# A change to a kernel

A Trainium2 kernel in raw Bass. Each change is traced through the code before it is run; then its result is given, and at the end why.

## The inputs

From the reference program:

~~~python
D_MODEL = 1024
BATCH = 1
SEQ = 256
DEPTH = 2
N_MIXERS = 2
CONV_WIDTH = 3
MLA_HEADS = 8
Q_LORA = 384
KV_LORA = 256
QK_NOPE = 128
QK_ROPE = 64
QK_HEAD = QK_NOPE + QK_ROPE
V_HEAD = 128
ROPE_THETA = 10000.0
ATTN_BLOCK = 128
PEER_HEADS = 8
PEER_KEYS = 128
PEER_EXPERTS = PEER_KEYS * PEER_KEYS
PEER_DKEY = 256
PEER_HALF = PEER_DKEY // 2
PEER_TOPK = 16
PEER_CHUNK = 128
NORM_EPS = 1e-6
kernel_name = "hybrid_shortconv_mla_peer_adaln"
_drawn_inputs = setup_inputs
def setup_inputs(seed: int = 0) -> dict:
    key = jax.random.key(seed)
    ks = jax.random.split(key, 24)
    f32 = jnp.float32
    n_conv = (DEPTH + N_MIXERS - 1) // N_MIXERS
    n_mla = DEPTH // N_MIXERS
    D = D_MODEL
    def nrm(k, shape, std):
        return jax.random.normal(k, shape, f32) * std
    def gain(k, shape):
        return 1.0 + 0.02 * jax.random.normal(k, shape, f32)
    x = jax.random.normal(ks[0], (BATCH, SEQ, D), f32)
    c = jax.random.normal(ks[1], (BATCH, D), f32)
    positions = jnp.broadcast_to(jnp.arange(SEQ, dtype=jnp.int32)[None, :], (BATCH, SEQ))
    return {
        "x": x,
        "c": c,
        "positions": positions,
        "tok_norm": gain(ks[2], (DEPTH, D)),
        "ch_norm": gain(ks[3], (DEPTH, D)),
        "ada_w": nrm(ks[4], (DEPTH, D, 6 * D), 0.5 * D ** -0.5),
        "ada_b": nrm(ks[5], (DEPTH, 6 * D), 0.02),
        "conv_in_w": nrm(ks[6], (n_conv, D, 3 * D), D ** -0.5),
        "conv_w": nrm(ks[7], (n_conv, CONV_WIDTH, D), CONV_WIDTH ** -0.5),
        "conv_out_w": nrm(ks[8], (n_conv, D, D), D ** -0.5),
        "mla_in_w": nrm(ks[9], (n_mla, D, Q_LORA + KV_LORA + QK_ROPE), D ** -0.5),
        "q_a_norm": gain(ks[10], (n_mla, Q_LORA)),
        "kv_a_norm": gain(ks[11], (n_mla, KV_LORA)),
        "q_b_w": nrm(ks[12], (n_mla, Q_LORA, MLA_HEADS * QK_HEAD), Q_LORA ** -0.5),
        "kv_b_w": nrm(ks[13], (n_mla, KV_LORA, MLA_HEADS * (QK_NOPE + V_HEAD)), KV_LORA ** -0.5),
        "q_norm": gain(ks[14], (n_mla, QK_HEAD)),
        "k_norm": gain(ks[15], (n_mla, QK_HEAD)),
        "mla_out_w": nrm(ks[16], (n_mla, MLA_HEADS * V_HEAD, D), (MLA_HEADS * V_HEAD) ** -0.5),
        "peer_q_w": nrm(ks[17], (DEPTH, D, PEER_HEADS * PEER_DKEY), D ** -0.5),
        "peer_subkeys": nrm(ks[18], (DEPTH, PEER_HEADS, 2, PEER_KEYS, PEER_HALF), PEER_HALF ** -0.5),
        "peer_u": nrm(ks[19], (DEPTH, PEER_EXPERTS, D), D ** -0.5),
        "peer_v": nrm(ks[20], (DEPTH, PEER_EXPERTS, D), 0.5),
    }
def setup_inputs(seed=0):
    import zlib
    import numpy as np
    out = dict(_drawn_inputs(seed))
    spreads = {}
    factors = {'tok_norm': 3.017,
     'ch_norm': 19.67,
     'q_a_norm': 8.0,
     'kv_a_norm': 8.0,
     'q_norm': 8.0,
     'k_norm': 8.0}
    for name, (base, spread) in spreads.items():
        noise = np.random.default_rng([zlib.crc32(name.encode()), seed]).standard_normal(out[name].shape)
        drawn = base * np.exp(spread * noise) if base else spread * noise
        out[name] = __import__('jax').numpy.asarray(drawn.astype(out[name].dtype))
    for name, factor in factors.items():
        out[name] = (out[name] * factor).astype(out[name].dtype)
    return out
~~~

## The kernel

This version passes the check below. Parts that the changes do not touch are left out, as marked.

~~~python
from contextlib import ExitStack
import numpy as np
import concourse.bass as bass
from concourse import mybir
F32 = mybir.dt.float32
F32R = mybir.dt.float32r
BF16 = mybir.dt.bfloat16
F16 = mybir.dt.float16
U32 = mybir.dt.uint32
I32 = mybir.dt.int32
ALU = mybir.AluOpType
ACT = mybir.ActivationFunctionType
AX = mybir.AxisListType
P = 128
D = 1024
KB = D // P
T = 256
TT = T // P
HEADS = 8
Q_LORA, KV_LORA, ROPE, NOPE, VH = 384, 256, 64, 128, 128
HALF_ROPE = ROPE // 2
QB, KVB = Q_LORA // P, KV_LORA // P
KEYS, TOPK = 128, 16
PAIRS = 2 * HEADS
SEL = HEADS * TOPK
EPS = 1e-6
QK_HEAD = NOPE + ROPE
RAW = 4
HI, LO = 4, 2
HI_LEAD = HI - 1
ADA = 4
ADA_FIRST = 40
QUART = KEYS // 4
AHEAD = QUART
GT = 16
DUP = 4
SEARCH = [p for h in range(0, HEADS, 2) for p in [("q", 2 * h + i) for i in range(4)] + [("u", h // 2)]]
EARLY = HEADS // 2
POOL_AHEAD = 3
TURN = (9, 13)
SCATTER = 15
FIRST = KEYS // 8
def groups_after(j):
    n = AHEAD - EARLY - SCATTER
    return range((j - SCATTER) * FIRST // n, (j - SCATTER + 1) * FIRST // n)
QUAD = 4
CANDS = 64
CAND_ROWS = ((0, 0, 1, 16), (16, 1, 3, 8), (40, 4, 4, 4), (56, 8, 8, 1))
G_SCALE = 2.0 ** 14
NEG = -3.0e38
C_ID, C_ONE, C_MASK = 0, 128, 256
C_HEAD = 640
C_GROUP = C_HEAD + 15
C_FIRST = C_GROUP + 12
C_SPREAD = C_FIRST + 8
C_FREQ = C_SPREAD + 2 * P
C_N = C_FREQ + 1
V_TOK, V_CH, V_ADAB, V_CONV, V_QA, V_KVA, V_QN, V_KN = 0, 16, 32, 128, 152, 155, 157, 160
V_N = 164
STAGES = [("conv_in", 24), ("conv_out", 8), ("sel0", 20), ("ahead0", 28), ("mix0", 192), ("last0", 32),
# ... lines 61 to 71 left out
WIDTHS = {BASE["q_b"] + _j: 2 * Q_LORA for _j in range(6)} | {BASE["k_b"] + _j: 2 * KV_LORA for _j in range(4)}
TWO_PI = 2.0 * np.pi
# ... lines 74 to 76 left out
ROUND = 12582912.0
def program(nc, xT_in, c_in, pos_in, vec_in, con_in, ada_in, pan_in, key_in, iota_in, u_in, v_in, out):
    ctx = ExitStack()
    with ctx:
        def sb(name, shape, dt=F32):
            return ctx.enter_context(nc.sbuf_tensor(name, shape, dt))
        def sem(name):
            return ctx.enter_context(nc.semaphore(name))
# ... lines 85 to 87 left out
        eps = sb("eps", [P, 1])
        crow = sb("crow", [P, D])
# ... lines 90 to 119 left out
        rms = ring_g[:, 4096:4608]
        rstd = ring_g[:, 4608:5120]
# ... lines 122 to 125 left out
        ada = arena[:, 10240:10240 + ADA * D].rearrange("p (a d) -> p a d", d=D)
        sq = arena[:, 0:2048]
# ... lines 128 to 170 left out
        banks = lambda b, n: ctx.enter_context(nc.psum_tensor(f"bank{b}", [P, n * 512], F32))
# ... lines 172 to 174 left out
        PAN = ps[0:2]
        STAT = ps[2]
        SC = ps[3:5]
        TR = ps[5:7]
        OV = ps[7]
        YB = ps[2:6]
        GB = ps[6:8]
        BC = [ps[b] for b in (0, 1, 3, 4, 5, 6)]
        silu_c = pair[:]
# ... lines 184 to 187 left out
        ident = con[:, C_ID:C_ID + P]
        ones = con[:, C_ONE:C_ONE + P]
# ... lines 190 to 196 left out
        hi_done = sem("panel_hi_ready")
        lo_done = sem("panel_lo_ready")
        pan_done = sem("panel_multiplied")
        evac = {n: sem(f"evacuated_{n}") for n, _ in STAGES}
        ada_landed = [sem(f"ada_landed{i}") for i in range(ADA)]
        ada_used = sem("ada_rows_used")
        ada1_landed = sem("ada1_landed")
        ada1_used = sem("ada1_used")
        ada_seen = sem("ada_slot_seen_free")
        s_silu = sem("silu_c_ready")
        s_c = sem("c_landed")
        rstd0 = sem("first_rstd_ready")
        by_rstd = sem("x_by_rstd_ready")
        gains0 = sem("first_gains_ready")
        by_gain = sem("x_by_gain_ready")
        x_ready = sem("x_ready")
        sq_ready = sem("squares_ready")
        sum_ready = sem("square_sums_ready")
        rms_ready = sem("rms_ready")
        sq_block = sem("block_squares_ready")
        sq_summed = sem("square_blocks_summed")
        scaled = sem("x_scaled")
        norm_hi = sem("normalised_hi_ready")
        norm_ready = sem("normalised_split")
        f32_ready = sem("activations_f32_ready")
# ... lines 222 to 272 left out
        def ring(stage, j, unroll=0, it=0):
            i = BASE[stage] + j
            step = unroll // RAW * 16
            return i % RAW, i % LO, it * step + 16 * (i // RAW + 1), it * unroll + (i + 1)
        @block.sync
        def _(sp):
            def load(src, index, stage, j, unroll=0, it=0, width=D):
                slot, _, _, n = ring(stage, j, unroll, it)
                sp.wait_ge(lo_done, n)
                sp.dma_start(raw[:, slot, 0:width], src[bass.ds(index, 1), :, 0:width].rearrange("o p n -> p (o n)")
                             ).then_inc(landed[slot], 16)
            def load_panel(stage, j, unroll=0, it=0, width=D):
                load(pan_in, it * unroll + (DENSE[stage] + j), stage, j, unroll, it, width)
            def load_ada(n, row, slot):
                sp.wait_ge(ada_used, n + 1)
                sp.dma_start(ada[:, slot, :], ada_in[bass.ds(row, 1)].rearrange("o p n -> p (o n)")
                             ).then_inc(ada_landed[slot], 16)
            def load_experts(l):
                k0 = KEYS * l
# ... lines 292 to 297 left out
                    for j in range(4):
                        load(u_in, it * 4 + (k0 + EARLY + j), f"ahead{l}", j, 4, it)
                for q in range(3):
                    with sp.Fori(0, 8) as it:
                        for e in range(4):
                            v = k0 + q * QUART + e
                            load(u_in, it * 4 + (v + AHEAD), f"mix{l}", 64 * q + 2 * e, 8, it)
                            load(v_in, it * 4 + v, f"mix{l}", 64 * q + 2 * e + 1, 8, it)
                with sp.Fori(0, 8) as it:
                    for j in range(4):
                        load(v_in, it * 4 + (k0 + 3 * QUART + j), f"last{l}", j, 4, it)
            sp.dma_start(crow[:], c_in.partition_broadcast(P)).then_inc(s_c, 16)
            for j in range(2):
                load_ada(j, KB + j, j)
            sp.dma_start(xT[:], xT_in).then_inc(s_const, 16)
            for j in range(2, ADA):
                load_ada(j, KB + j, j)
            sp.dma_start(con[:, 0:C_MASK], con_in[:, 0:C_MASK]).then_inc(s_const, 16)
            sp.dma_start(vec[:], vec_in).then_inc(s_const, 16)
            for j in range(ADA, KB):
                load_ada(j, KB + j, j % ADA)
            for j in range(2):
                load_panel("conv_in", j)
            for j in range(KB):
                load_ada(KB + j, j, j % ADA)
            for j in range(2, RAW):
                load_panel("conv_in", j)
            with sp.Fori(0, 2) as it:
                for b in range(4):
                    for j in range(3):
                        load_ada(it * 12 + (16 + 3 * b + j), it * 12 + (16 + 3 * b + j), (3 * b + j) % ADA)
                    for j in range(3):
                        load_panel("conv_in", 3 * b + j + RAW, 12, it)
            for j in range(4):
                load_panel("conv_out", RAW + j)
            sp.dma_start(keys, key_in[0]).then_inc(s_key, 16)
            load_experts(0)
            for j in range(RAW):
                load_panel("mla_in", j)
            sp.wait_ge(x_ready, 2)
            sp.dma_start(posi, pos_in.partition_broadcast(P)).then_inc(s_pos, 16)
            for j in range(RAW, 7):
                load_panel("mla_in", j)
# ... lines 341 to 356 left out
        def _(pe):
            def product(bank, slots, col0, kb, act0, acts=norm_act):
                for k in range(kb):
                    w = slice(col0 + k * P, col0 + (k + 1) * P)
                    pe.matmul(bank, w_hi[:, slots[0], w], acts[0][act0 + k], start=(k == 0), stop=False)
                    pe.matmul(bank, w_hi[:, slots[0], w], acts[1][act0 + k], start=False, stop=False)
                    last = pe.matmul(bank, w_lo[:, slots[1], w], acts[0][act0 + k], start=False, stop=(k == kb - 1))
                return last
            def wait_panel(stage, j, unroll=0, it=0):
                slots = wait_split(stage, j, unroll, it)
                pe.wait_ge(evac[stage], it * unroll + (j + 1))
                return slots
            def first_pair(hi, lo, count, slots, acts=norm_act):
                for half, p in [(half, p) for half in range(2) for p in range(2)]:
                    s = slots[p]
                    for k in range(half * KB // 2, (half + 1) * KB // 2):
                        if p == 0:
                            pe.wait_ge(hi, count + k + 1)
                        w = slice(k * P, (k + 1) * P)
                        pe.matmul(PAN[p][:, 0:T], w_hi[:, s[0], w], acts[0][k], start=(k == 0), stop=False)
                        pe.matmul(PAN[p][:, 0:T], w_lo[:, s[1], w], acts[0][k], start=False, stop=False)
                for p, s in enumerate(slots):
                    for k in range(KB):
                        if p == 0:
                            pe.wait_ge(lo, count + k + 1)
                        w = slice(k * P, (k + 1) * P)
                        mm = pe.matmul(PAN[p][:, 0:T], w_hi[:, s[0], w], acts[1][k], start=False, stop=(k == KB - 1))
                    mm.then_inc(pan_done, 1)
            def full_panel(stage, j, unroll=0, it=0, acts=norm_act):
                slots = wait_panel(stage, j, unroll, it)
                product(PAN[j % 2][:, 0:T], slots, 0, KB, 0, acts).then_inc(pan_done, 1)
            def square_sums(n):
                for t in range(TT):
                    pe.wait_ge(sq_ready, n - 1 + t + 1)
                    for k in range(KB):
                        mm = pe.matmul(STAT[:, t * P:(t + 1) * P], ones, sq[:, t * D + k * P:t * D + (k + 1) * P],
                                       start=(k == 0), stop=(k == KB - 1))
                mm.then_inc(sum_ready, 1)
            def block_square_sum(n):
                pe.wait_ge(sq_summed, n // 2)
                pe.matmul(STAT[:, 0:T], ones, sq_sum, start=True, stop=False)
                pe.wait_ge(sq_block, KB * n // 2)
                pe.matmul(STAT[:, 0:T], ones, sq[:, (KB - 1) * T:KB * T], start=False, stop=True).then_inc(sum_ready, 1)
            def wait_split(stage, j, unroll, it):
                slot, lo_slot, _, n = ring(stage, j, unroll, it)
                pe.wait_ge(lo_done, n + RAW)
                return slot, lo_slot
            def wait_u(l, stage, j, unroll, it, nth):
                slots = wait_split(stage, j, unroll, it)
                pe.wait_ge(pan_read[l], nth)
                return slots
            def u_panel(l, stage, j, unroll, it, nth, bank):
                product(bank[:, 0:T], wait_u(l, stage, j, unroll, it, nth), 0, KB, 0).then_inc(pan_done, 1)
            def v_panel(stage, j, unroll, it, par, e):
                slots = wait_split(stage, j, unroll, it)
                for t in range(TT):
                    a = slice(e * T + t * P, e * T + (t + 1) * P)
                    for wt, parts in ((wt_hi, (0, 1)), (wt_lo, (0,))):
                        for v in parts:
                            for n in range(2):
                                mm = pe.matmul(YB[2 * t + n][:], wt[:, par, a], (w_hi, w_lo)[v][:, slots[v], n * 512:(n + 1) * 512],
                                               start=False, stop=False, skip_group_check=True)
                mm.then_inc(pan_done, 1)
            def scatter_side(l, par, count):
                pe.wait_ge(hot_ready, count)
                pe.wait_ge(g_read, count + 1)
                hb = hot_b[:, par, :].rearrange("p (t b) -> p t b", t=GT)
                hg = hot_g[:, par, :].rearrange("p (t a) -> p t a", t=GT)
                for t in range(GT):
                    o = t % (GT // 2) * 2 * QUART
                    mm = pe.matmul(GB[t // (GT // 2)][:, o:o + 2 * QUART], hb[:, t, :], hg[:, t, :], start=True,
                                   stop=True)
                mm.then_inc(g_done, 1)
            def scatter(l, par, count):
                pe.wait_ge(hot_ready, count)
                pe.wait_ge(g_read, count)
                hb = hot_b[:, par, :].rearrange("p (t b) -> p t b", t=GT)
                hg = hot_g[:, par, :].rearrange("p (t x a) -> p t x a", x=2, t=GT)
                for t in range(GT):
                    for x in range(2):
                        mm = pe.matmul(GB[par][:, t * QUART:(t + 1) * QUART], hb[:, t, :], hg[:, t, x, :],
                                       start=(x == 0), stop=(x == 1))
                mm.then_inc(g_done, 1)
# ... lines 440 to 442 left out
                def scores(i, h, p):
                    pe.wait_ge(pan_read[l], i + 3)
                    pe.wait_ge(sc_used, 16 * l + 2 * h + p + 1)
                    for t in range(TT):
                        mm = pe.matmul(SC[p][:, t * P:(t + 1) * P], q_sb[:, p, t * P:(t + 1) * P],
                                       keys[:, (2 * h + p) * KEYS:(2 * h + p + 1) * KEYS], start=True, stop=True)
                    mm.then_inc(sc_done, 1)
# ... lines 450 to 456 left out
                def turn(t):
                    pe.wait_ge(dec_done, TT * l + t + 1)
                    for n, src in enumerate((eab[:, (2 * t) * SEL:(2 * t + 1) * SEL],
                                             eab[:, (2 * t + 1) * SEL:(2 * t + 2) * SEL], gate[:, t, :])):
                        mm = pe.transpose(GB[t][:, n * P:(n + 1) * P], src, ident)
                    mm.then_inc(idx_done, 1)
# ... lines 463 to 494 left out
            def latent_sums(bank, n, k0, blocks):
                pe.wait_ge(lat_sq, n)
                for k in range(blocks):
                    mm = pe.matmul(bank[:, 0:T], ones, sqn[:, (k0 + k) * T:(k0 + k + 1) * T],
                                   start=(k == 0), stop=(k == blocks - 1))
                mm.then_inc(lat_sum, 1)
            def head_sums(bank, n, nope, rope):
                pe.wait_ge(head_sq, n)
                for h in range(HEADS):
                    pe.matmul(bank[0:HEADS, 0:T], con[:, C_HEAD + 7 - h:C_HEAD + 15 - h], nope[:, h * T:(h + 1) * T],
                              start=(h == 0), stop=False)
                for i, (src, c) in enumerate(rope):
                    mm = pe.matmul(bank[0:HEADS, 0:T], con[:, c:c + HEADS], src, start=False,
                                   stop=(i == len(rope) - 1))
                mm.then_inc(head_sum, 1)
            def attention():
# ... lines 511 to 533 left out
                for n, bank in enumerate((SC[0], SC[1], TR[0], TR[1])):
                    for k in range(KVB):
# ... lines 536 to 539 left out
                        mm = pe.matmul(bank[:], act_hi[:, a], w_lo[:, lo_slots[k], w], start=False, stop=(k == KVB - 1))
                mm.then_inc(pan_done, 2)
                head_sums(STAT, 2, sqk, [(sqkr[:, x * T:(x + 1) * T], C_FIRST) for x in range(2)])
                for i in range(10):
# ... lines 544 to 551 left out
                    for e in range(2):
# ... lines 553 to 557 left out
                        mm = pe.matmul(BC[i % len(BC)][:, e * T:(e + 1) * T], w, r, start=True, stop=True)
                    mm.then_inc(bc_done, 1)
                pe.wait_ge(qz_ready, 1)
                pe.wait_ge(qk_ready, 1)
                for i in range(HEADS + 3):
                    if i < HEADS:
# ... lines 564 to 566 left out
                        for t, (c0, c1) in enumerate(((0, P), (P, 3 * P))):
# ... lines 568 to 570 left out
                            for x in range(2):
                                z0 = (2 * h + x) * T + t * P
                                k0 = (2 * x + h // 4) * T
                                mm = pe.matmul(o, qz[:, z0:z0 + P], rot[:, k0:k0 + n], start=False, stop=(x == 1))
                        mm.then_inc(s_done, 1)
                    if 2 <= i <= HEADS + 1:
                        h = i - 2
# ... lines 578 to 580 left out
                        for b in range(3):
                            mm = pe.transpose(TR[h % 2][:, b * P:(b + 1) * P], s_sb[:, h % 3, b * P:(b + 1) * P], ident)
                        mm.then_inc(p_tr, 1)
                    if i >= 3:
                        h = i - 3
# ... lines 586 to 589 left out
                        v0, v1 = vv[:, h * VH:(h + 1) * VH], vv[:, D + h * VH:D + (h + 1) * VH]
                        pe.matmul(o[:, 0:P], v0, pT[:, h % 2, 0:P], start=True, stop=True)
                        pe.matmul(o[:, P:2 * P], v0, pT[:, h % 2, P:2 * P], start=True, stop=False)
                        pe.matmul(o[:, P:2 * P], v1, pT[:, h % 2, 2 * P:3 * P], start=False, stop=True
                                  ).then_inc(o_done, 1)
                pe.wait_ge(o_copied, HEADS)
                with pe.Fori(0, 2) as it:
                    for j in range(4):
                        full_panel("mla_out", j, 4, it)
            pe.sem_inc(pan_done, HI)
            pe.sem_inc(g_done, 2)
            pe.wait_ge(s_const, 48)
            square_sums(1)
            first_pair(norm_hi, norm_ready, 0, [wait_panel("conv_in", p) for p in range(2)])
            for j in range(2, 24):
                full_panel("conv_in", j)
            first_pair(conv_hi, conv_split, 0, [wait_panel("conv_out", p) for p in range(2)], conv_act)
            for j in range(2, 8):
                full_panel("conv_out", j, acts=conv_act)
            peer(0)
            attention()
            peer(1)
        @block.scalar
        def _(act):
            def split_hi(stage, j, unroll=0, it=0):
                slot, _, count, n = ring(stage, j, unroll, it)
                width = D if unroll else WIDTHS.get(BASE[stage] + j, D)
                act.wait_ge(landed[slot], count)
                act.wait_ge(pan_done, n)
                nc.scalar.copy(w_hi[:, slot, 0:width], raw[:, slot, 0:width]).then_inc(hi_done, 1)
            def split_act(n, c0, width):
                act.wait_ge(f32_ready, n)
                nc.scalar.copy(act_hi[:, c0:c0 + width], lat[:, c0:c0 + width]).then_inc(act_hi_ready, 1)
            def warm(func):
                nc.scalar.activation(warm_to[:], eps[:], func)
            def squares(t):
                by_block = lambda a, w: a.rearrange("p (k t) -> p k t", t=w)
                nc.scalar.activation(by_block(sq[:, t * D:(t + 1) * D], P), by_block(xT[:], T)[:, :, t * P:(t + 1) * P],
                                     ACT.Square).then_inc(sq_ready, 1)
            def rms_of(n):
                act.wait_ge(sum_ready, n)
                nc.scalar.activation(rms[:, 0:T], STAT[:, 0:T], ACT.Sqrt, bias=eps[:], scale=1.0 / D
                                     ).then_inc(rms_ready, 1)
            def normalise(n, l, s0):
                for k in range(KB):
                    act.wait_ge(scaled, KB * (n - 1) + k + 1)
                    c = l * 48 + s0 * KB + k
                    nc.scalar.activation(act_hi[:, k * T:(k + 1) * T], act32[:, k * T:(k + 1) * T],
                                         ACT.Identity, bias=mod[:, c:c + 1]).then_inc(norm_hi, 1)
            def conv_high(k):
                act.wait_ge(conv_gated, k + 1 if k < KB // 2 else KB)
                if k >= KB // 2 + 2:
                    act.wait_ge(conv_split, k - 1)
                nc.scalar.copy(conv_act[0][k], conv_ps[k]).then_inc(conv_hi, 1)
            def residual_panels(stage, after):
                warm(ACT.Sqrt)
                for i in range(KB):
                    act.wait_ge(evac[stage], i + 3)
                    c = slice(i * T, (i + 1) * T)
                    nc.scalar.activation(sq[:, c], xT[:, c], ACT.Square).then_inc(sq_block, 1)
                    split_hi(*((stage, i + HI_LEAD) if i + HI_LEAD < KB else (after, i + HI_LEAD - KB)))
            def gelu(l, stage, j, unroll, it, bank, slot):
                act.wait_ge(pan_done, ring(stage, j, unroll, it)[3] + HI)
                nc.scalar.activation(ring_g[:, bass.ds(slot * T, T)], bank[:, 0:T], ACT.Gelu).then_inc(pan_read[l], 1)
            def copy_gates(quarter, par, count, token0):
                act.wait_ge(g_done, count + 2)
                g = arena[:, quarter % 2 * QUART * T:(quarter % 2 + 1) * QUART * T].rearrange("p (a t) -> p a t", t=T)
                nc.scalar.copy(g[:, :, bass.ds(token0, GT)], GB[par][:].rearrange("p (t a) -> p a t", a=QUART)
                               ).then_inc(g_read, 1)
            def copy_first(quarter, count, token0):
                act.wait_ge(g_done, count + 2)
                g = arena[:, quarter % 2 * QUART * T:(quarter % 2 + 1) * QUART * T].rearrange("p (a t) -> p a t", t=T)
                for n in range(2):
                    i = nc.scalar.copy(g[:, :, bass.ds(token0 + n * (GT // 2), GT // 2)],
                                       GB[n][:].rearrange("p (t x a) -> p x a t", x=2, a=QUART)[:, 0])
                i.then_inc(g_first, 1)
            def split_weighted(par, count):
                act.wait_ge(w_mul, count)
                nc.scalar.copy(wt_hi[:, par, :], w32[:]).then_inc(wt_hi_ready, 1)
            def peer(l):
                rms_of(2 * l + 2)
# ... lines 671 to 673 left out
                for i, (kind, n) in enumerate(SEARCH):
                    split_hi(f"sel{l}", i + HI_LEAD)
                    if kind == "q":
                        act.wait_ge(pan_done, ring(f"sel{l}", i)[3] + HI)
                        nc.scalar.copy(q_sb[:, n % 2, :], PAN[i % 2][:, 0:T]).then_inc(pan_read[l], 1)
                    else:
                        gelu(l, f"sel{l}", i, 0, 0, PAN[i % 2], n)
                def turned(t):
                    act.wait_ge(idx_done, TT * l + t + 1)
                    nc.scalar.mul(g32_t[:, t * P:(t + 1) * P], GB[t][:, 2 * P:3 * P], G_SCALE
                                  ).then_inc(gate_copied, 1)
                    for n, to in enumerate((ia_t, ib_t)):
                        i = nc.scalar.copy(to[:, t * P * DUP:(t + 1) * P * DUP].rearrange("p (t r) -> p t r", r=DUP),
                                           GB[t][:, n * P:(n + 1) * P].unsqueeze(2).broadcast_to([P, P, DUP]))
                    i.then_inc(idx_copied, 1)
# ... lines 689 to 712 left out
                def last_body(it, end):
                    for s in range(2):
                        if not (end and s and l):
                            split_hi(f"last{l}", 2 * s + HI_LEAD, 4, it)
                        if not (end and s):
                            split_weighted(1 - s, it * 2 + (64 * l + 48 + s + 2))
                        if not (end and l):
                            split_hi(f"last{l}", 2 * s + 1 + HI_LEAD, 4, it)
                with act.Fori(0, 7) as it:
                    last_body(it, False)
                last_body(7, True)
                act.wait_ge(pan_done, ring(f"last{l}", 31)[3] + HI)
                for n in range(2):
                    i = nc.scalar.mul(yrow[:, n * 512:(n + 1) * 512], YB[n][:], 1.0 / G_SCALE)
                i.then_inc(y0_copied, 1)
                if l == 0:
                    warm(ACT.Sqrt)
                    for t in range(TT):
                        act.wait_ge(yt_added, 2 * t + 2)
                        squares(t)
            act.sem_inc(g_read, 2)
            act.wait_ge(s_c, 16)
            nc.scalar.activation(crow[:], crow[:], ACT.Silu).then_inc(s_silu, 1)
            act.wait_ge(s_silu, 1)
            nc.scalar.copy(silu_c, crow[:]).then_inc(s_silu, 1)
            act.wait_ge(s_const, 48)
            for t in range(TT):
                squares(t)
            act.wait_ge(s_eps, 1)
            warm(ACT.Sqrt)
            rms_of(1)
            for j in range(2):
                split_hi("conv_in", j)
            act.wait_ge(by_rstd, 1)
            act.wait_ge(gains0, 1)
            for k in range(KB):
                c = slice(k * T, (k + 1) * T)
                nc.scalar.activation(act32[:, c], act32[:, c], ACT.Copy, scale=gain[:, k:k + 1]).then_inc(by_gain, 1)
            act.wait_ge(by_gain, KB)
            normalise(1, 0, 0)
            split_hi("conv_in", 2)
            for it in range(2):
                for b in range(4):
                    for j in range(3):
                        split_hi("conv_in", 12 * it + 3 * b + j + HI_LEAD)
                    if it == 0:
                        conv_high(b)
            act.wait_ge(pan_done, ring("conv_in", 23)[3] + HI)
            for k in range(KB // 2, KB):
                conv_high(k)
# ... lines 763 to 799 left out
            for i, bank in enumerate((OV, STAT)):
                act.wait_ge(head_sum, i + 1)
                nc.scalar.activation(rms[0:HEADS, i * T:(i + 1) * T], bank[0:HEADS, 0:T], ACT.Sqrt,
                                     bias=eps[0:HEADS], scale=1.0 / QK_HEAD).then_inc(head_rms, 1)
            warm(ACT.Exp)
            split_hi("v_b", 1 + HI_LEAD)
# ... lines 806 to 812 left out
            for i in range(HEADS + 3):
                if 2 <= i <= HEADS + 1:
                    act.wait_ge(p_tr, i - 1)
                    nc.scalar.copy(pT[:, i % 2, :], TR[i % 2][:, 0:384]).then_inc(p_copied, 1)
                if i < HEADS:
                    act.wait_ge(s_masked, i + 1)
# ... lines 819 to 823 left out
                if i >= 3:
                    h = i - 3
                    act.wait_ge(o_done, h + 1)
                    nc.scalar.copy(act_hi[:, h * T:(h + 1) * T], (OV, STAT)[h % 2][:, 0:T]).then_inc(o_hi, 1)
            residual_panels("mla_out", "sel1")
            peer(1)
        @block.gpsimd
        def _(pool):
            def split_lo(stage, j, unroll=0, it=0):
                slot, lo_slot, _, n = ring(stage, j, unroll, it)
                width = D if unroll else WIDTHS.get(BASE[stage] + j, D)
                pool.wait_ge(hi_done, n)
                pool.wait_ge(pan_done, n + HI - LO)
                pool.tensor_tensor(w_lo[:, lo_slot, 0:width], raw[:, slot, 0:width],
                                   w_hi[:, slot, 0:width].bitcast(F32), ALU.subtract).then_inc(lo_done, 1)
            def select_panels(l):
                with pool.Fori(0, 5) as it:
                    for j in range(4):
                        split_lo(f"sel{l}", j, 4, it)
                for j in range(POOL_AHEAD):
                    split_lo(f"ahead{l}", j)
            split_lo("conv_in", 0)
            pool.wait_ge(s_const, 48)
            pool.wait_ge(rstd0, 1)
            pool.tensor_tensor(act32.rearrange("p (k t) -> p k t", t=T), xT[:].rearrange("p (k t) -> p k t", t=T),
                               rstd[:, 0:T].unsqueeze(1).broadcast_to([P, KB, T]), ALU.mult).then_inc(by_rstd, 1)
            for j in range(1, 24):
                split_lo("conv_in", j)
            with pool.Fori(0, 2) as it:
                for j in range(4):
                    split_lo("conv_out", j, 4, it)
            select_panels(0)
            with pool.Fori(0, 96 - ADA_FIRST) as it:
                pool.wait_ge(ada1_used, it + 1)
                pool.sem_inc(ada_seen, 1)
                pool.dma_start(ada1[:], ada_in[bass.ds(it + ADA_FIRST, 1)].rearrange("o p n -> p (o n)")
                               ).then_inc(ada1_landed, 16)
            pool.wait_ge(lo_done, ring("mla_in", 0)[3] + RAW)
            for j in range(1, 7):
                split_lo("mla_in", j)
# ... lines 864 to 871 left out
        def _(dve):
            def split_lo(stage, j, unroll=0, it=0):
                slot, lo_slot, _, n = ring(stage, j, unroll, it)
                width = D if unroll else WIDTHS.get(BASE[stage] + j, D)
                dve.wait_ge(hi_done, n)
                dve.wait_ge(pan_done, n + HI - LO)
                dve.tensor_tensor(w_lo[:, lo_slot, 0:width], raw[:, slot, 0:width], w_hi[:, slot, 0:width].bitcast(F32),
                                  ALU.subtract).then_inc(lo_done, 1)
            def split_act(n, c0, width):
                dve.wait_ge(act_hi_ready, n)
                dve.tensor_tensor(act_lo[:, c0:c0 + width], lat[:, c0:c0 + width],
                                  act_hi[:, c0:c0 + width].bitcast(F32), ALU.subtract).then_inc(act_ready, 1)
            def wait_product(stage, j, unroll=0, it=0):
                dve.wait_ge(pan_done, ring(stage, j, unroll, it)[3] + HI)
            def mod_col(l, s):
                return l * 48 + s * KB
            def modulation(col, n, sums=ada_sum):
                dve.drain()
                dve.tensor_tensor(mod[:, bass.ds(col, n)], sums[:, 0:n], vec[:, bass.ds(col + V_ADAB, n)], ALU.add)
                dve.drain()
            def ada_row(row, step, it, j, by=silu_c):
                slot = row % ADA
                dve.wait_ge(ada_landed[slot], it * (step // ADA * 16) + 16 * (row // ADA + 1))
                dve.tensor_tensor_reduce(out=ada[:, slot, :], in0=ada[:, slot, :], in1=by, scale=1.0,
                                         scalar=0.0, op0=ALU.mult, op1=ALU.add, accum_out=conv_sum[:, j:j + 1]
                                         ).then_inc(ada_used, 1)
            def ada1_row(n, j):
                dve.wait_ge(ada1_landed, n * 16 + 16)
                dve.tensor_tensor_reduce(out=ada1[:], in0=ada1[:], in1=crow[:], scale=1.0, scalar=0.0, op0=ALU.mult,
                                         op1=ALU.add, accum_out=ada_sum[:, j:j + 1]).then_inc(ada1_used, 1)
            def inverse_rms(n):
                dve.wait_ge(rms_ready, n)
                dve.reciprocal(rstd[:, 0:T], rms[:, 0:T])
            def gains(l, g0, s0):
                sc = mod_col(l, s0 + 1)
                dve.scalar_tensor_tensor(out=gain[:], in0=mod[:, sc:sc + KB], scalar=1.0, in1=vec[:, g0:g0 + KB],
                                         op0=ALU.add, op1=ALU.mult)
                dve.drain()
            def scale_x(release=True):
                dve.drain()
                for k in range(KB):
                    c = slice(k * T, (k + 1) * T)
                    i = dve.scalar_tensor_tensor(out=act32[:, c], in0=xT[:, c], scalar=gain[:, k:k + 1],
                                                 in1=rstd[:, 0:T], op0=ALU.mult, op1=ALU.mult)
                    if release:
                        i.then_inc(scaled, 1)
            def normalised_lo(n, l, s0):
                sh = mod_col(l, s0)
                for k in range(KB):
                    dve.wait_ge(norm_hi, KB * (n - 1) + k + 1)
                    c = slice(k * T, (k + 1) * T)
                    dve.scalar_tensor_tensor(out=act_lo[:, c], in0=act32[:, c], scalar=mod[:, sh + k:sh + k + 1],
                                             in1=act_hi[:, c].bitcast(F32), op0=ALU.add, op1=ALU.subtract
                                             ).then_inc(norm_ready, 1)
            def add_to_x(stage, l, last_count):
                dve.drain()
                dve.sem_inc(evac[stage], 2)
                for j in range(KB):
                    wait_product(stage, j)
                    xk = xT[:, j * T:(j + 1) * T]
                    dve.scalar_tensor_tensor(out=xk, in0=PAN[j % 2][:, 0:T], scalar=mod[:, mod_col(l, 2) + j:mod_col(l, 2) + j + 1],
                                             in1=xk, op0=ALU.mult, op1=ALU.add).then_inc(evac[stage], 1)
                    if j < KB - 1:
                        dve.drain()
# ... lines 936 to 944 left out
            def best_first(sets, release=0):
                for src, vals, _, _ in sets:
                    dve.max(vals[:, 0:8], src)
                dve.drain()
                for src, vals, idx, _ in sets:
                    dve.max_index(idx[:, 0:8], vals[:, 0:8], src)
                for i, (src, vals, _, spare) in enumerate(sets):
                    r = dve.match_replace(spare, vals[:, 0:8], src, NEG)
                    if i % TT == TT - 1 and i < release * TT:
                        r.then_inc(sc_used, 1)
                dve.drain()
            def best_second(sets):
                for _, vals, _, spare in sets:
                    dve.max(vals[:, 8:16], spare)
                dve.drain()
                for _, vals, idx, spare in sets:
                    dve.max_index(idx[:, 8:16], vals[:, 8:16], spare)
                dve.drain()
# ... lines 963 to 966 left out
                def halves(h):
                    return [(SC[p][:, t * P:(t + 1) * P], tops[:, t, p, :],
                             top_i[:, t, (p * HEADS + h) * TOPK:(p * HEADS + h + 1) * TOPK],
                             work[:, (2 * p + t) * P:(2 * p + t + 1) * P]) for p in range(2) for t in tiles]
                def pairs(h):
                    return [(cands[:, t, :], best_v[:, t, h * TOPK:(h + 1) * TOPK],
                             best_p[:, t, h * TOPK:(h + 1) * TOPK], cwork[:, t * CANDS:(t + 1) * CANDS]) for t in tiles]
                def add_halves():
                    for c0, i0, rows, width in CAND_ROWS:
                        dve.tensor_tensor(cands[:, :, c0:c0 + rows * width].rearrange("p t (i j) -> p t i j", j=width),
                                          tops[:, :, 0, i0:i0 + rows].unsqueeze(3).broadcast_to([P, TT, rows, width]),
                                          tops[:, :, 1, 0:width].unsqueeze(2).broadcast_to([P, TT, rows, width]), ALU.add)
                    dve.drain()
# ... lines 980 to 990 left out
                def next_lo():
                    split_lo(f"ahead{l}", next(lows))
# ... lines 993 to 1074 left out
            def second_key_hots(par, count, token0):
                dve.wait_ge(g_done, count)
                dve.tensor_tensor(wide(hot_b[:, par, :]), each(ib_t, KEYS, token0), numbers(0, KEYS), ALU.is_equal)
            def first_key_hots(quarter, par, token0):
                dve.tensor_tensor(wide(hot_a[:, par, :]), each(ia_t, QUART, token0),
                                  numbers(quarter * QUART, QUART), ALU.is_equal)
                dve.drain()
                for x, g in enumerate((gh_t, gl_t)):
                    part = hot_g[:, par, :].rearrange("p (t x a r) -> p t x a r", t=GT, x=2, r=DUP)[:, :, x]
                    i = dve.tensor_tensor(part, wide(hot_a[:, par, :]), each(g, QUART, token0), ALU.mult)
                i.then_inc(hot_ready, 1)
            def add_gates(quarter, nth, token0):
                dve.wait_ge(g_first, nth)
                g = arena[:, quarter % 2 * QUART * T:(quarter % 2 + 1) * QUART * T].rearrange("p (a t) -> p a t", t=T)
                for n in range(2):
                    two = GB[n][:].rearrange("p (t x a) -> p x a t", x=2, a=QUART)
                    to = g[:, :, bass.ds(token0 + n * (GT // 2), GT // 2)]
                    i = dve.tensor_tensor(to, two[:, 1], to, ALU.add)
                i.then_inc(g_read, 1)
            def weigh(slot, key, count):
                dve.drain()
                dve.wait_ge(g_read, count)
                dve.tensor_tensor(w32[:], ring_g[:, bass.ds(slot * T, 2 * T)], arena[:, bass.ds(key * T, 2 * T)],
                                  ALU.mult).then_inc(w_mul, 1)
            def split_weighted(par, count):
                dve.wait_ge(wt_hi_ready, count)
                dve.tensor_tensor(wt_lo[:, par, :], w32[:], wt_hi[:, par, :].bitcast(F32), ALU.subtract
                                  ).then_inc(wt_ready, 1)
# ... lines 1103 to 1134 left out
                def last_body(it, end):
                    for s in range(2):
                        split_lo(f"last{l}", 2 * s + 1, 4, it)
                        if not (end and s):
                            weigh(it * 4 + (2 * s + 2), it * 4 + (QUART + 2 * s + 2), 64 * l + 64 + 2)
                        if not (end and s and l):
                            split_lo(f"last{l}", 2 * s + 2, 4, it)
                        if not (end and s):
                            split_weighted(1 - s, it * 2 + (64 * l + 48 + s + 2))
                    if l == 0:
                        ada1_row(it + 48, 0)
                        modulation(it + (ADA_FIRST + 48), 1)
# ... lines 1147 to 1165 left out
            def peer(l):
                gains(l, V_CH + l * KB, 3)
                inverse_rms(2 * l + 2)
                scale_x()
                normalised_lo(2 * l + 2, l, 3)
                select(l)
                experts(l)
# ... lines 1173 to 1200 left out
            def attention():
# ... lines 1202 to 1214 left out
                def latents(n, k0, blocks):
                    r = rstd[:, (n - 1) * T:n * T]
                    dve.wait_ge(lat_rms, n)
                    dve.reciprocal(r, rms[:, (n - 1) * T:n * T])
                    dve.drain()
                    for k in range(k0, k0 + blocks):
                        lk = lat[:, k * T:(k + 1) * T]
                        dve.scalar_tensor_tensor(out=lk, in0=lk, scalar=vec[:, V_QA + k:V_QA + k + 1], in1=r,
                                                 op0=ALU.mult, op1=ALU.mult)
                    dve.drain()
                    dve.sem_inc(f32_ready, 1)
# ... lines 1226 to 1247 left out
                dve.wait_ge(head_rms, 1)
                dve.reciprocal(rstd[0:HEADS, 0:T], rms[0:HEADS, 0:T]).then_inc(head_rstd, 1)
                wait_product("v_b", 1)
                for n, bank in enumerate((SC[0], SC[1], TR[0], TR[1])):
# ... lines 1252 to 1271 left out
                dve.wait_ge(head_rms, 2)
                dve.reciprocal(rstd[0:HEADS, T:2 * T], rms[0:HEADS, T:2 * T]).then_inc(head_rstd, 1)
                dve.drain()
                dve.wait_ge(trig, 1)
# ... lines 1276 to 1310 left out
                                          ALU.subtract).then_inc(o_copied, 1)
                add_to_x("mla_out", 1, 3)
            dve.memset(eps[:], EPS)
            dve.memset(zero[:].bitcast(F32), 0.0)
            dve.memset(u_pad[:, 0:2], 0.0).then_inc(s_eps, 1)
            dve.sem_inc(lo_done, RAW)
            dve.sem_inc(ada_used, ADA)
            dve.sem_inc(ada1_used, 1)
            dve.sem_inc(sc_used, 2)
            dve.sem_inc(evac["conv_in"], 2)
            dve.wait_ge(s_silu, 1)
            for j in range(KB):
                ada_row(j, 0, 0, j, crow[:])
                if j == 5:
                    dve.wait_ge(rms_ready, 1)
                    dve.reciprocal(rstd[:, 0:T], rms[:, 0:T]).then_inc(rstd0, 1)
            dve.wait_ge(s_const, 48)
            modulation(KB, KB, conv_sum)
            gains(0, V_TOK, 0)
            dve.sem_inc(gains0, 1)
            dve.wait_ge(s_silu, 2)
            for half in range(2):
                for j in range(4):
                    ada_row(KB + 4 * half + j, 0, 0, j)
                modulation(4 * half, 4, conv_sum)
                dve.sem_inc(scaled, 4)
            normalised_lo(1, 0, 0)
            def conv_low(k):
                dve.wait_ge(conv_hi, k + 1)
                dve.tensor_tensor(conv_act[1][k], conv_ps[k], conv_act[0][k].bitcast(F32), ALU.subtract
                                  ).then_inc(conv_split, 1)
            for it in range(2):
                for b in range(4):
                    if b:
                        ada_row(15 + 3 * b, 12, it, 3 * b - 1)
                    wait_product("conv_in", 12 * it + 3 * b)
                    dve.tensor_copy(c_sb, PAN[3 * b % 2][:, 0:T]).then_inc(evac["conv_in"], 1)
                    ada_row(16 + 3 * b, 12, it, 3 * b)
                    dve.drain()
                    wait_product("conv_in", 12 * it + 3 * b + 1)
                    dve.tensor_tensor(u_pad[:, 2:2 + T], PAN[(3 * b + 1) % 2][:, 0:T], c_sb, ALU.mult
                                      ).then_inc(evac["conv_in"], 1)
                    dve.drain()
                    tap = lambda i: vec[:, it * 4 + V_CONV + i * KB + b:it * 4 + V_CONV + i * KB + b + 1]
# ... lines 1355 to 1362 left out
                    dve.drain()
                    wait_product("conv_in", 12 * it + 3 * b + 2)
                    dve.tensor_tensor(conv_ps[4 * it + b], PAN[(3 * b + 2) % 2][:, 0:T], conv_t, ALU.mult
                                      ).then_inc(evac["conv_in"], 1)
                    dve.drain()
                    dve.sem_inc(conv_gated, 1)
# ... lines 1369 to 1378 left out
def shape_constants():
# ... lines 1380 to 1392 left out
    con[:, C_FREQ] = np.tile(freq.astype(np.float32), 4)
    return con
def kernel(x, c, positions, tok_norm, ch_norm, ada_w, ada_b, conv_in_w, conv_w, conv_out_w,
# ... lines 1396 to 1399 left out
    def cols(v):
        return np.ascontiguousarray(v).reshape(-1, P).T
    def panels(w):
        k, n = w.shape[0] // P, w.shape[1] // P
        return w.reshape(k, P, n, P).transpose(2, 1, 0, 3).reshape(n, P, k * P)
    def packed(p, per):
        n, _, w = p.shape
        out = np.zeros((n // per, P, D), p.dtype)
        out[:, :, 0:per * w] = p.reshape(n // per, per, P, w).transpose(0, 2, 1, 3).reshape(n // per, P, per * w)
        return out
# ... lines 1410 to 1415 left out
    conv_in = np.stack([ci[KB:2 * KB], ci[2 * KB:3 * KB], ci[0:KB]], 1).reshape(3 * KB, P, D)
    lora = Q_LORA + KV_LORA
    rope_in = [np.tile(mla_in_w[0][:, lora + h * HALF_ROPE:lora + (h + 1) * HALF_ROPE], (1, 4)) for h in range(2)]
# ... lines 1419 to 1427 left out
    ropes = lambda v: [np.tile(v[NOPE + h * HALF_ROPE:NOPE + (h + 1) * HALF_ROPE], 4)[:, None] for h in range(2)]
# ... lines 1429 to 1447 left out
    ins = [nc.dram_tensor("in_" + n, a.shape, mybir.dt.from_np(a.dtype), kind="ExternalInput").ap() for n, a in arrays.items()]
    out = nc.dram_tensor("out", (P, KB * T), F32, kind="ExternalOutput").ap()
# ... lines 1450 to 1453 left out
~~~

## The check

Each version is built for the chip and then run in the instruction-level simulator with its race detector on. The run must end, and the outputs must be finite and agree with the reference within bounds. A version can fail by a data race, a semaphore race, a deadlock, NaN or inf, wrong values, a read of memory that it has not written, or a refusal by the build. The simulator fills memory that was never written with NaN and refuses most reads of bytes that still belong to an earlier tile.

## Change 1, to the kernel above

~~~diff
--- before.py
+++ after.py
@@ -28,7 +28,7 @@
 RAW = 4
 HI, LO = 4, 2
 HI_LEAD = HI - 1
-ADA = 4
+ADA = 6
 ADA_FIRST = 40
 QUART = KEYS // 4
 AHEAD = QUART
@@ -206,6 +206,8 @@
         s_silu = sem("silu_c_ready")
         s_c = sem("c_landed")
         rstd0 = sem("first_rstd_ready")
+        rstd0_spread = sem("first_rstd_spread")
+        rstd0_copied = sem("first_rstd_of_all_tokens_ready")
         by_rstd = sem("x_by_rstd_ready")
         gains0 = sem("first_gains_ready")
         by_gain = sem("x_by_gain_ready")
@@ -307,25 +309,22 @@
                     for j in range(4):
                         load(v_in, it * 4 + (k0 + 3 * QUART + j), f"last{l}", j, 4, it)
             sp.dma_start(crow[:], c_in.partition_broadcast(P)).then_inc(s_c, 16)
-            for j in range(2):
-                load_ada(j, KB + j, j)
+            load_ada(0, KB, 0)
             sp.dma_start(xT[:], xT_in).then_inc(s_const, 16)
-            for j in range(2, ADA):
-                load_ada(j, KB + j, j)
             sp.dma_start(con[:, 0:C_MASK], con_in[:, 0:C_MASK]).then_inc(s_const, 16)
             sp.dma_start(vec[:], vec_in).then_inc(s_const, 16)
-            for j in range(ADA, KB):
+            for j in range(1, KB):
                 load_ada(j, KB + j, j % ADA)
             for j in range(2):
                 load_panel("conv_in", j)
             for j in range(KB):
-                load_ada(KB + j, j, j % ADA)
+                load_ada(KB + j, j, (KB + j) % ADA)
             for j in range(2, RAW):
                 load_panel("conv_in", j)
             with sp.Fori(0, 2) as it:
                 for b in range(4):
                     for j in range(3):
-                        load_ada(it * 12 + (16 + 3 * b + j), it * 12 + (16 + 3 * b + j), (3 * b + j) % ADA)
+                        load_ada(it * 12 + (16 + 3 * b + j), it * 12 + (16 + 3 * b + j), (16 + 3 * b + j) % ADA)
                     for j in range(3):
                         load_panel("conv_in", 3 * b + j + RAW, 12, it)
             for j in range(4):
@@ -599,7 +598,17 @@
             pe.sem_inc(pan_done, HI)
             pe.sem_inc(g_done, 2)
             pe.wait_ge(s_const, 48)
-            square_sums(1)
+            for t in range(TT):
+                pe.wait_ge(sq_ready, t + 1)
+                for k in range(KB):
+                    mm = pe.matmul(STAT[:, t:t + 1], sq[:, t * D + k * P:t * D + (k + 1) * P], ones[:, 0:1],
+                                   start=(k == 0), stop=(k == KB - 1))
+            mm.then_inc(sum_ready, 1)
+            pe.wait_ge(rstd0, 1)
+            for t in range(TT):
+                mm = pe.matmul(STAT[:, T + t * P:T + (t + 1) * P], rstd[:, t:t + 1].broadcast_to([P, P]), ident,
+                               start=True, stop=True)
+            mm.then_inc(rstd0_spread, 1)
             first_pair(norm_hi, norm_ready, 0, [wait_panel("conv_in", p) for p in range(2)])
             for j in range(2, 24):
                 full_panel("conv_in", j)
@@ -732,15 +741,18 @@
                         squares(t)
             act.sem_inc(g_read, 2)
             act.wait_ge(s_c, 16)
+            nc.scalar.activation(silu_c, crow[:], ACT.Silu).then_inc(s_silu, 1)
             nc.scalar.activation(crow[:], crow[:], ACT.Silu).then_inc(s_silu, 1)
-            act.wait_ge(s_silu, 1)
-            nc.scalar.copy(silu_c, crow[:]).then_inc(s_silu, 1)
             act.wait_ge(s_const, 48)
             for t in range(TT):
                 squares(t)
             act.wait_ge(s_eps, 1)
             warm(ACT.Sqrt)
-            rms_of(1)
+            act.wait_ge(sum_ready, 1)
+            nc.scalar.activation(rms[:, 0:TT], STAT[:, 0:TT], ACT.Sqrt, bias=eps[:], scale=1.0 / D
+                                 ).then_inc(rms_ready, 1)
+            act.wait_ge(rstd0_spread, 1)
+            nc.scalar.copy(rstd[:, T:2 * T], STAT[:, T:2 * T]).then_inc(rstd0_copied, 1)
             for j in range(2):
                 split_hi("conv_in", j)
             act.wait_ge(by_rstd, 1)
@@ -842,12 +854,11 @@
                         split_lo(f"sel{l}", j, 4, it)
                 for j in range(POOL_AHEAD):
                     split_lo(f"ahead{l}", j)
-            split_lo("conv_in", 0)
             pool.wait_ge(s_const, 48)
-            pool.wait_ge(rstd0, 1)
+            pool.wait_ge(rstd0_copied, 1)
             pool.tensor_tensor(act32.rearrange("p (k t) -> p k t", t=T), xT[:].rearrange("p (k t) -> p k t", t=T),
-                               rstd[:, 0:T].unsqueeze(1).broadcast_to([P, KB, T]), ALU.mult).then_inc(by_rstd, 1)
-            for j in range(1, 24):
+                               rstd[:, T:2 * T].unsqueeze(1).broadcast_to([P, KB, T]), ALU.mult).then_inc(by_rstd, 1)
+            for j in range(24):
                 split_lo("conv_in", j)
             with pool.Fori(0, 2) as it:
                 for j in range(4):
@@ -889,10 +900,10 @@
                 dve.drain()
                 dve.tensor_tensor(mod[:, bass.ds(col, n)], sums[:, 0:n], vec[:, bass.ds(col + V_ADAB, n)], ALU.add)
                 dve.drain()
-            def ada_row(row, step, it, j, by=silu_c):
+            def ada_row(row, step, it, j):
                 slot = row % ADA
                 dve.wait_ge(ada_landed[slot], it * (step // ADA * 16) + 16 * (row // ADA + 1))
-                dve.tensor_tensor_reduce(out=ada[:, slot, :], in0=ada[:, slot, :], in1=by, scale=1.0,
+                dve.tensor_tensor_reduce(out=ada[:, slot, :], in0=ada[:, slot, :], in1=silu_c, scale=1.0,
                                          scalar=0.0, op0=ALU.mult, op1=ALU.add, accum_out=conv_sum[:, j:j + 1]
                                          ).then_inc(ada_used, 1)
             def ada1_row(n, j):
@@ -1320,10 +1331,10 @@
             dve.sem_inc(evac["conv_in"], 2)
             dve.wait_ge(s_silu, 1)
             for j in range(KB):
-                ada_row(j, 0, 0, j, crow[:])
+                ada_row(j, 0, 0, j)
                 if j == 5:
                     dve.wait_ge(rms_ready, 1)
-                    dve.reciprocal(rstd[:, 0:T], rms[:, 0:T]).then_inc(rstd0, 1)
+                    dve.reciprocal(rstd[:, 0:TT], rms[:, 0:TT]).then_inc(rstd0, 1)
             dve.wait_ge(s_const, 48)
             modulation(KB, KB, conv_sum)
             gains(0, V_TOK, 0)
~~~

### Trace

**Step 1. The hunks in order.**
- `ADA = 6`: `ada` becomes `arena[:, 10240:16384]`, `ada_landed` gets six semaphores, and `dve.sem_inc(ada_used, ADA)` adds 6.
- Two new semaphores, `rstd0_spread` and `rstd0_copied`.
- SP: row 0, then `xT`, `con`, `vec`, then rows 1 to 7; later slots become `(KB + j) % ADA` and `(16 + 3 * b + j) % ADA`.
- PE: `square_sums(1)` becomes one-column sums in `STAT[:, 0:2]`, then a spread into `STAT[:, 256:512]`.
- ACT: `silu_c` is computed straight from `crow`; the root covers two columns; a copy fills `rstd[:, 256:512]`.
- Pool: the multiply reads `rstd[:, T:2 * T]` and comes before `split_lo("conv_in", 0)`.
- DVE: every `ada_row` reads `silu_c`; the reciprocal covers two columns.

**Step 2. Do slots and landing counts agree?**
The wait is `it * (step // ADA * 16) + 16 * (row // ADA + 1)` on slot `row % ADA`.
Rows 0 to 5 use slots 0 to 5 at count 16, and rows 6 and 7 use slots 0 and 1 at 32.
Row 8 loads into `(8+0)%6` = 2 and DVE waits for 32, the second load there.
Row 16 goes to slot 4 at 48, after loads 4 and 10.
At `it = 1`, that row is load 28, with 32 + 48 = 80; slot 4 received 4, 10, 16, 22 and 28, which is five loads.
The last row is 39: printed as row 27 at `it = 1`, slot 3, 32 + 80 = 112; loads 3, 9, ..., 39 are seven.
Twelve is a multiple of six, so the loop keeps the slots.

**Step 3. Can a slot be overwritten early, or can two loads share one count?**
`sp.wait_ge(ada_used, n + 1)` with 6 seeded means that n − 5 rows are used, so row n − 6 is finished before load n.
For n = 6 the wait is 7, one row used. For n = 39 it is 40, 34 rows used, rows 0 to 33.
One load per slot is in flight, as the Trainium skill asks of a DMA semaphore.

**Step 4. Does the larger `ada` overlap something?**
The gates view `arena` as `quarter % 2 * QUART * T` plus 8192, so columns up to 16384 exist, and 10240 + 6144 = 16384 fits exactly.
`sq` holds 0 to 2048. Other views on columns 14336 to 16384 stand in lines left out, so no overlap can be shown or excluded. The gates come after the ada rows are consumed.

**Step 5. Are the new sums right?**
`pe.matmul(STAT[:, t:t + 1], sq[:, t * D + k * P:...], ones[:, 0:1], ...)` has a stationary [128 features, 128 tokens] and a moving [128, 1].
The result is [128 tokens, 1], summed over eight blocks. `squares` stores `sq` by token half, then block, then token, which matches.
Does the start for t = 1 harm column 0? It clears bits over the bank, not data, and the first group is already complete, so column 0 keeps its sum.
PE waits `sq_ready` 1 then 2, and `s_const` 48 covers `ones` and `ident`. `con` is loaded by SP without a cast, so these operands are consistent with fp32.

**Step 6. Root, reciprocal, spread.**
ACT waits `sum_ready` 1 and writes `rms[:, 0:2]`; DVE waits `rms_ready` 1 and writes `rstd[:, 0:2]`; PE waits `rstd0` 1.
For the spread, the stationary entry is `rstd[k, t]` for every column m, and the moving is `ident`. So out[m, n] = rstd[n, t] on every partition, in token order t·128 + n.
The zero-step stationary operand stays within one partition row, and it is a read.
ACT copies all 256 columns after `rstd0_spread`; Pool waits for `rstd0_copied`. `ring_g[:, 4864:5120]` is therefore written before it is read.

**Step 7. Can PE and ACT meet in the STAT bank?**
The spread starts only after `rstd0`, which follows the completion of ACT's root. ACT reads again only after the last spread matmul's increment; PE completes matmuls in order.
The next STAT user must follow `first_pair`, which waits `norm_hi`, itself after `by_rstd` and so after the copy. Closed, even should `conv_ps` include that bank.

**Step 8. `silu_c`.**
The first activation writes `pair` and the second overwrites `crow` in place. Is the removed wait needed? It protected a read of `crow` after its write; now `silu_c` no longer depends on the second instruction.
The remaining hazard is the second writing what the first reads, with the reader earlier on ACT and no wait between them.
DVE's `s_silu` 1 now means that `pair` is ready, and all eight first rows read `silu_c`. `s_silu` 2 still precedes any later use of `crow` by `ada1_row`.
Both increments come from ACT in order. Should `pair` be PSUM, one PSUM input is legal on DVE, and it was already that operand for row 8 onward.
`pair` must already be disjoint from STAT, since the old sums wrote STAT while `silu_c` was live.

**Step 9. Deadlock?**
SP issues crow, row 0, the three constants and rows 1 to 5 with only the seeds. Row 6 needs one used row, which needs only `s_silu` 1.
DVE stops at j = 5 for `rms_ready`, whose chain is `s_const`, `sq_ready`, `sum_ready` and `s_eps`; none of it needs a later row.
Then `rstd0` releases PE, `rstd0_spread` releases ACT, and `rstd0_copied` releases Pool.
ACT's `split_hi` 0 and 1 need panels that SP loads after row 7, with `ada_used` at 8, two used rows. These are available before the DVE stop.
Pool multiplies, then splits 0 and 1 on `hi_done` 1 and 2; panel 2 waits for ACT's `normalise`, which depends on DVE rows 8 to 15. SP's row 15 needs ten used rows, and panels 2 and 3 come behind it; neither depends on Pool.
In the loop, n = 16 to 18 needs 11 to 13 rows, then panel 4 needs `lo_done` 5, given by Pool's first split. In the next block n = 21 needs 16 rows, all available from the pre-loop rows. For b = 2, n = 24 needs 19, so row 18, used at the start of DVE's b = 1. The window is wider than before, so these waits come earlier in the row order.

**Step 10. Remaining places.**
`lo_done` counts are unchanged, since Pool still emits 24 splits. DVE later rewrites `rstd[:, 0:T]` after PE's reads, by the `norm_hi` chain. Four more semaphores are added; the total cannot be formed from the printed lines.

**Step 11. Weighing.**
No fault follows. The riskiest new access is Pool's read of the spread `rstd`, closed by `pool.wait_ge(rstd0_copied, 1)`. The unseen use of arena columns 14336 to 16384 remains the main uncertainty. The forecast is a pass.

Verdict before the run: it passes the check (chance of passing: 82 in 100).

### Result

The version passed the check. It also gave the right result on a Trainium2 chip.

## Why change 1 passed

A near version failed with a data race:

~~~text
PsumBankConflict: PSUM bank conflict (core 0): DVE READ(bank5) and the earlier Activation READ(bank5) both use PSUM bank 5, partitions 0-31, and nothing orders them: the earlier instruction is Activation instruction #2 and engine DVE is only synchronized with Activation instructions through #1.
Prior Instruction I-8277 : ACT TensorCopy wait:S[silu_c_ready]>=1 out=[dt.float32@crow_set:[[1024, 128], [1, 1024]]] in=[dt.float32@bank5_set:[[1024, 128], [1, 1024]]]  update:S[silu_c_ready]++1
[cut]
~~~

From that version to this one:

~~~diff
--- before.py
+++ after.py
@@ -743,6 +743,5 @@
             act.wait_ge(s_c, 16)
             nc.scalar.activation(silu_c, crow[:], ACT.Silu).then_inc(s_silu, 1)
-            act.wait_ge(s_silu, 1)
-            nc.scalar.copy(crow[:], silu_c).then_inc(s_silu, 1)
+            nc.scalar.activation(crow[:], crow[:], ACT.Silu).then_inc(s_silu, 1)
             act.wait_ge(s_const, 48)
             for t in range(TT):
~~~

The riskiest place is `silu_c`, which is `pair[:]` and, by the message's `@bank5_set`, starts in PSUM bank 5; its 1024 fp32 columns are two banks wide. After this change DVE's first `ada_row` reads it as soon as `dve.wait_ge(s_silu, 1)` passes, which orders DVE behind ACT's first instruction only. Whatever ACT does next must therefore stay off those banks, or be ordered against DVE's reads.

`nc.scalar.activation(crow[:], crow[:], ACT.Silu)` does: it reads and writes SBUF alone. It comes after the first activation on ScalarE's FIFO.

The near version instead had `nc.scalar.copy(crow[:], silu_c)`. The message shows that copy reading bank 5 on the same `S[silu_c_ready]>=1` that releases DVE, with DVE "only synchronized with Activation instructions through #1". Two engines then read one bank with nothing between them. The PSUM page of the Trainium skill says that colliding reads count as collisions, return wrong data and raise an error; the message likewise reports two unordered reads of one bank as a conflict.

The unchanged kernel also had an activation and then a copy, but its ACT copy wrote `silu_c`, the first rows read `crow[:]`, and `dve.wait_ge(s_silu, 2)` came before any row that read `silu_c`.

The trace in hindsight. Step 8 decided it, for `pair` being readable after count 1. It never asked whether ACT's second instruction touches the bank that DVE is reading, which is the risk the near version shows. It left open whether `pair` is PSUM; the message puts it in bank 5.

Step 9 holds: Pool's split of panel 2 waits for `hi_done` 3, which ACT gives after `normalise`, while SP's load of panel 2 waits only for `lo_done` 3, met by the seed of 4.

Step 4 rested on left-out views of `arena`; the pass settles that for the simulator, and the chip run gave the right result.

To carry over. When a change lets a second engine read a PSUM tile earlier, list every later instruction of the producing engine on that bank, reads included, and check that the semaphore count waited for covers it or that it is ordered behind the second engine's reads.
